# A change to a kernel

A Trainium2 kernel in Tile. Each change is traced through the code before it is run; then its result is given, and at the end why.

## The inputs

From the reference program:

~~~python
D_MODEL = 1024
BATCH = 1
SEQ = 512
DEPTH = 1
CHUNK = 64
N_PREV_CHUNKS = 8
HEAD_DIM = 64
N_HEADS_A = 8
REL_CLIP = 128
N_HEADS_B = 8
N_KV_B = 2
N_IDX_HEADS = 8
IDX_DIM = 64
TOPK_MAX = 256
Q_BLOCK = 128
ROPE_THETA = 500000.0
ROT_DIM = HEAD_DIM // 4
D_FF = 2816
EPS = 1e-6
WIDTH_A = N_HEADS_A * HEAD_DIM
WIDTH_B = N_HEADS_B * HEAD_DIM
WIDTH_KV_B = N_KV_B * HEAD_DIM
SPLIT_SIZES = (WIDTH_A, WIDTH_A, WIDTH_A,
               WIDTH_B, WIDTH_KV_B, WIDTH_KV_B,
               N_IDX_HEADS * IDX_DIM, IDX_DIM,
               N_IDX_HEADS,
               D_MODEL, D_MODEL)
D_IN = sum(SPLIT_SIZES)
N_MIXERS = 2
SB_HEADS = 16
SB_HEAD_DIM = D_MODEL // SB_HEADS
LRU_WIDTH = D_MODEL
LRU_BLOCKS = 16
LRU_BLOCK_W = LRU_WIDTH // LRU_BLOCKS
LRU_C = 8.0
CONV_W = 4
NORM_EPS = 1e-6
_drawn_inputs = setup_inputs
def setup_inputs(seed=0):
    out = dict(first_inputs(seed))
    for name, value in second_inputs(seed + 1).items():
        if name != "x":
            out[name + "_2"] = value
    return out
def setup_inputs(seed=0):
    import zlib
    import numpy as np
    out = dict(_drawn_inputs(seed))
    spreads = {}
    factors = {'n1_g': 4.362,
     'n2_g': 4.548,
     'rel_bias': 4.402,
     'n3_g': 6.512,
     'l0_ff1_norm_2': 6.249,
     'l0_mix_norm_2': 4.459,
     'l0_sb_q_norm_2': 8.0,
     'l0_sb_k_norm_2': 8.0,
     'l0_ff2_norm_2': 8.0}
    for name, (base, spread) in spreads.items():
        noise = np.random.default_rng([zlib.crc32(name.encode()), seed]).standard_normal(out[name].shape)
        drawn = base * np.exp(spread * noise) if base else spread * noise
        out[name] = __import__('jax').numpy.asarray(drawn.astype(out[name].dtype))
    for name, factor in factors.items():
        out[name] = (out[name] * factor).astype(out[name].dtype)
    return out
~~~

## The kernel

This version passes the check below.

~~~python
from contextlib import ExitStack
import numpy as np
import concourse.bass as bass
import concourse.tile as tile
from concourse import mybir
from concourse._compat import with_exitstack
F32 = mybir.dt.float32
F32R = mybir.dt.float32r
AF = mybir.ActivationFunctionType
OP = mybir.AluOpType
PSUM = bass.MemoryType.PSUM
P = 128
S = 512
D = 1024
KD = 8
DFF = 2816
NF = 22
EPS = 1e-6
NEG = -1e30
TAKEN = -3e38
T_QI, T_KI, T_QA, T_KA, T_QB, T_KB, T_GA, T_GB = 0, 4, 5, 9, 13, 17, 18, 26
N_T = 34
VCOLS = 648
VH = 324
G_N1, G_N2, G_N3, G_NF, G_F1, G_MX, G_F2 = range(7)
class Flow:
    def __init__(self):
        self.t = 0
        self.due = []
        self.dense = None
    def at(self, delay, fn):
        self.due.append((self.t + delay, fn))
    def fire(self):
        while True:
            now = [d for d in self.due if d[0] <= self.t]
            if not now:
                return
            self.due = [d for d in self.due if d[0] > self.t]
            for _, fn in now:
                fn()
    def pull(self, n):
        for _ in range(n):
            if self.dense is None or next(self.dense, 0) == 0:
                self.dense = None
                return False
            self.t += 1
            self.fire()
        return True
    def settle(self):
        while self.due:
            self.t += 1
            self.fire()
@with_exitstack
def block_kernel(ctx: ExitStack, tc: tile.TileContext, a, out):
    nc = tc.nc
    dve, act, pe, pool = nc.vector, nc.scalar, nc.tensor, nc.gpsimd
    consts = ctx.enter_context(tc.tile_pool(name="consts", bufs=1))
    wpool = ctx.enter_context(tc.tile_pool(name="wpool", bufs=3))
    slots = ctx.enter_context(tc.tile_pool(name="slots", bufs=NSLOT))
    small = ctx.enter_context(tc.tile_pool(name="small", bufs=8))
    psum = ctx.enter_context(tc.tile_pool(name="psum", bufs=8, space=PSUM))
    if MANUAL is not None:
        ctx.enter_context(tc.manual_schedule(**MANUAL))
    def sl(dt=F32):
        return slots.tile([P, S], dt, name="sl", tag="sl")
    def bank():
        return psum.tile([P, S], F32, name="ps", tag="ps")
    plan = []
    for n in range(2 * NF):
        plan.append((a["f1_in"][n], 1024))
    def out_chunks(w):
        for m in range(KD):
            for k0, nk in ((0, 8), (8, 8), (16, 6)):
                plan.append((w[m][:, k0 * P:(k0 + nk) * P], nk * P))
    def v_chunks(w, half):
        for c0, nk in ((0, 3), (3, 3), (6, 2)):
            plan.append((w[half][:, c0 * VH:(c0 + nk) * VH], nk * VH))
    def sv_chunks(half):
        for c in range(4):
            plan.append((a["sb_v"][half][:, c * 1024:(c + 1) * 1024], 1024))
    out_chunks(a["f1_out"])
    v_chunks(a["mix_v"], 0)
    for n in MIX_HEAD:
        plan.append((a["mix_t"][n], 1024))
    v_chunks(a["mix_v"], 1)
    for n in MIX_BODY:
        plan.append((a["mix_t"][n], 1024))
    for m in range(KD):
        plan.append((a["br"][m][:, :512], 512))
    for m in range(KD):
        plan.append((a["br"][m][:, 512:], 512))
    for m in range(KD):
        plan.append((a["w_out"][m], 1024))
    for n in range(2 * NF):
        plan.append((a["f2_in"][n], 1024))
    out_chunks(a["f2_out"])
    for n in range(2 * NF):
        plan.append((a["f3_in"][n], 1024))
    out_chunks(a["f3_out"])
    for kind, n in SB_ORDER:
        if kind == "v":
            sv_chunks(n)
        else:
            plan.append((a["sb_qk"][n], 1024))
            plan.append((a["sb_qk"][8 + n], 1024))
    for m in range(KD):
        plan.append((a["sb_o"][m], 1024))
    for n in range(2 * NF):
        plan.append((a["f4_in"][n], 1024))
    out_chunks(a["f4_out"])
    raws, ready, taken = [], [], [0]
    def load_ahead():
        while len(raws) < len(plan) and len(raws) < taken[0] + SPLIT_AHEAD + RAW_BUFS:
            src, n = plan[len(raws)]
            raw = wpool.tile([P, 1024], F32, name="wraw", tag="wraw", bufs=RAW_BUFS)
            nc.sync.dma_start(raw[:, :n], src)
            raws.append(raw)
    def split_ahead():
        while len(ready) < len(plan) and len(ready) < taken[0] + SPLIT_AHEAD:
            c = len(ready)
            raw, n = raws[c], plan[c][1]
            wh = wpool.tile([P, 1024], F32R, name="wh", tag="wh", bufs=SPLIT_AHEAD + 1)
            wl = wpool.tile([P, 1024], F32R, name="wl", tag="wl", bufs=SPLIT_AHEAD + 1)
            act.activation(wh[:, :n], raw[:, :n], AF.Copy)
            dve.tensor_tensor(wl[:, :n], raw[:, :n], wh[:, :n].bitcast(F32), op=OP.subtract)
            ready.append((wh, wl))
            raws[c] = None
            load_ahead()
    def weight(src, n):
        c = taken[0]
        assert str(plan[c][0]) == str(src) and plan[c][1] == n, (c, plan[c], src)
        got = ready[c]
        ready[c] = None
        taken[0] = c + 1
        load_ahead()
        return got
    def split(x):
        h = sl(F32R)
        l = sl(F32R)
        act.activation(h, x, AF.Copy)
        dve.tensor_tensor(l, x, h.bitcast(F32), op=OP.subtract)
        return h, l
    def mm3(ps, wh, wl, xh, xl, start, stop):
        pe.matmul(ps, wh, xh, start=start, stop=False)
        pe.matmul(ps, wh, xl, start=False, stop=False)
        pe.matmul(ps, wl, xh, start=False, stop=stop)
    x = [consts.tile([P, S], F32, name=f"x{k}") for k in range(KD)]
    gains = consts.tile([P, 58], F32, name="gains")
    nc.scalar.dma_start(gains, a["gains"])
    raw0 = None
    for k in range(KD):
        (nc.scalar if k % 2 else nc.sync).dma_start(x[k], a["x"][k])
        if k == 1:
            load_ahead()
    cmat = consts.tile([P, 4 * P], F32, name="cmat")
    nc.scalar.dma_start(cmat, a["cmat"])
    ones = cmat[:, 0:P]
    ident = cmat[:, P:2 * P]
    later = cmat[:, 2 * P:3 * P]
    halves = cmat[:, 3 * P:4 * P]
    act.preload_act_table_set("natural_log_exp_and_others")
    def gain(n, k):
        return gains[:, n * 8 + k:n * 8 + k + 1]
    epst = consts.tile([P, 1], F32, name="epst")
    dve.memset(epst, EPS)
    def rsqrt(out_t, ps, scale):
        y = sl()
        act.activation(y, ps, AF.Ln, scale=scale, bias=epst)
        act.activation(y, y, AF.Exp, scale=-0.5)
        t = sl()
        dve.scalar_tensor_tensor(t, y, -0.5 * scale, y, op0=OP.mult, op1=OP.mult)
        dve.scalar_tensor_tensor(t, ps, EPS / scale, t, op0=OP.add, op1=OP.mult)
        dve.scalar_tensor_tensor(out_t, t, 1.5, y, op0=OP.add, op1=OP.mult)
    class Norm:
        def __init__(self):
            self.acc = None
        def add(self, t, scale=1.0):
            if self.acc is None:
                self.acc = sl()
                act.activation(self.acc, t, AF.Square, scale=scale)
            else:
                sq = sl()
                act.activation(sq, t, AF.Square, scale=scale)
                dve.tensor_tensor(self.acc, self.acc, sq, op=OP.add)
        def total(self):
            ps = bank()
            pe.matmul(ps, ones, self.acc, start=True, stop=True)
            return ps
        def rstd(self):
            ps = self.total()
            act.preload_act_table_set("natural_log_exp_and_others")
            r = sl()
            rsqrt(r, ps, 1.0 / D)
            return r
    def scaled_split(t, g):
        h = sl(F32R)
        l = sl(F32R)
        act.activation(h, t, AF.Copy, scale=g)
        dve.scalar_tensor_tensor(l, t, g, h.bitcast(F32), op0=OP.mult, op1=OP.subtract)
        return h, l
    def proj(ps, src, n, xs, k0=0, total=KD):
        wh, wl = weight(src, n)
        nk = n // P
        for k in range(nk):
            c = slice(k * P, (k + 1) * P)
            mm3(ps, wh[:, c], wl[:, c], xs[k0 + k][0], xs[k0 + k][1], k0 + k == 0, k0 + k == total - 1)
            if k == nk - 1:
                split_ahead()
            yield 1
    def run(g):
        for _ in g:
            pass
    def ffn(xs, rstd, w_in, w_out, done, lag=2):
        hid = []
        rs = None
        wait = []
        def finish(pg, pu):
            g = sl()
            dve.tensor_tensor(g, pg, rs, op=OP.mult)
            act.activation(g, g, AF.Silu)
            dve.tensor_tensor(g, pu, g, op=OP.mult)
            hid.append(split(g))
        for f in range(NF):
            pg, pu = bank(), bank()
            run(proj(pg, w_in[2 * f], 1024, xs))
            run(proj(pu, w_in[2 * f + 1], 1024, xs))
            wait.append((pg, pu))
            if f == 0:
                rs = rstd()
            if f + 1 >= lag:
                for w in wait:
                    finish(*w)
                wait = []
        for m in range(KD):
            ps = bank()
            for k0, nk in ((0, 8), (8, 8), (16, 6)):
                run(proj(ps, w_out[m][:, k0 * P:(k0 + nk) * P], nk * P, hid, k0, NF))
            t = sl()
            dve.scalar_tensor_tensor(t, ps, 0.5, rs, op0=OP.mult, op1=OP.mult)
            dve.tensor_tensor(x[m], x[m], t, op=OP.add)
            done(m)
    norm = Norm()
    xs = []
    for k in range(KD):
        xs.append(scaled_split(x[k], gain(G_N1, k)))
        if k < 2:
            split_ahead()
    def rstd1():
        for k in range(KD):
            norm.add(x[k])
        return norm.rstd()
    later_r = consts.tile([P, P], F32R, name="later_r")
    dve.tensor_copy(later_r, later)
    ones_r = consts.tile([P, P], F32R, name="ones_r")
    dve.tensor_copy(ones_r, ones)
    cc = consts.tile([P, KD], F32, name="cc")
    dve.tensor_tensor(cc, gains[:, G_NF * 8:G_NF * 8 + 8], gains[:, G_F1 * 8:G_F1 * 8 + 8], op=OP.mult)
    qg = consts.tile([P, 1], F32, name="qg")
    dve.tensor_scalar(qg, gains[:, 56:57], 0.125, None, op0=OP.mult)
    adm = consts.tile([P, P], F32, name="adm")
    pool.memset(adm, 0.0)
    pool.memset(adm[0:64, 64:128], NEG)
    nrm2 = Norm()
    hs = []
    def done1(m):
        nrm2.add(x[m])
        hs.append(scaled_split(x[m], gain(G_N2, m)))
    ffn(xs, rstd1, a["f1_in"], a["f1_out"], done1, lag=3)
    F = Flow()
    cs = [sl(), sl()]
    nc.scalar.dma_start(cs[0], a["rope"][0])
    nc.scalar.dma_start(cs[1], a["rope"][1])
    turned = [sl(), sl()]
    for t in turned:
        pool.memset(t, 0.0)
    def column_of(r, out_c):
        pt = bank()
        for b in range(4):
            pe.transpose(pt[:, b * P:(b + 1) * P], r[:, b * P:(b + 1) * P], ident)
        for b in range(4):
            dve.tensor_copy(out_c[:, b:b + 1], pt[:, b * P:b * P + 1])
    rcol = consts.tile([P, 4], F32, name="rcol")
    state = {}
    T = {}
    def evac(ps, scale=1.0):
        t = sl()
        if scale == 1.0:
            dve.tensor_tensor(t, ps, state["r"], op=OP.mult)
        else:
            dve.scalar_tensor_tensor(t, ps, scale, state["r"], op0=OP.mult, op1=OP.mult)
        return t
    def rope(t, n):
        r = turned[0]
        turned.reverse()
        for b in (0, 64):
            nc.scalar.dma_start(r[b:b + 8, :], t[b + 8:b + 16, :])
            nc.scalar.dma_start(r[b + 8:b + 16, :], t[b:b + 8, :])
        def finish():
            u = sl()
            dve.tensor_tensor(u, r, cs[1], op=OP.mult)
            dve.tensor_tensor(t, t, cs[0], op=OP.mult)
            dve.tensor_tensor(t, t, u, op=OP.add)
            T[n] = t
        F.at(5, finish)
    def t_tile(n):
        ps = bank()
        yield from proj(ps, a["mix_t"][n], 1024, hs)
        def finish():
            scale = 0.125 if n < T_KI or T_QA <= n < T_KA or T_QB <= n < T_KB else 1.0
            t = evac(ps, scale)
            if n <= T_KI or T_QB <= n <= T_KB:
                F.at(2, lambda: rope(t, n))
            else:
                T[n] = t
        F.at(1, finish)
    vab = [sl() for _ in range(4)]
    vb = consts.tile([P, 4, 136], F32, name="vb")
    wsc = consts.tile([P, 4, 8], F32, name="wsc")
    def v_tile(half):
        pv = [bank() for _ in range(4)]
        for c0, nk in ((0, 3), (3, 3), (6, 2)):
            wh, wl = weight(a["mix_v"][half][:, c0 * VH:(c0 + nk) * VH], nk * VH)
            for b in range(4):
                for k in range(nk):
                    kk = c0 + k
                    hh, hl = hs[kk][0][:, b * P:(b + 1) * P], hs[kk][1][:, b * P:(b + 1) * P]
                    c = slice(k * VH, (k + 1) * VH)
                    pe.matmul(pv[b][:, :VH], hh, wh[:, c], start=kk == 0, stop=False)
                    pe.matmul(pv[b][:, :VH], hh, wl[:, c], start=False, stop=False)
                    pe.matmul(pv[b][:, :VH], hl, wh[:, c], start=False, stop=kk == KD - 1)
                if b == 3:
                    split_ahead()
                yield 1
        def finish():
            for b in range(4):
                r = rcol[:, b:b + 1]
                if half == 0:
                    dve.tensor_scalar(vb[:, b, :], pv[b][:, :136], r, None, op0=OP.mult)
                    dve.tensor_scalar(vab[b][:, :VH - 136], pv[b][:, 136:VH], r, None, op0=OP.mult)
                else:
                    dve.tensor_scalar(vab[b][:, VH - 136:], pv[b][:, :VH], r, None, op0=OP.mult)
            if half == 0:
                dve.tensor_scalar(wsc, vb[:, :, 128:136], 8.0 ** -0.5, None, op0=OP.mult)
        if half == 0:
            state["r"] = nrm2.rstd()
            F.at(6, lambda: column_of(state["r"], rcol))
            F.at(7, finish)
        else:
            F.at(1, finish)
    def head_dense():
        yield from v_tile(0)
        for n in MIX_HEAD:
            yield from t_tile(n)
    ga = {}
    oa, ob = [None] * 4, [None] * 4
    def body_dense():
        yield from v_tile(1)
        for n in MIX_BODY:
            yield from t_tile(n)
        for m in range(KD):
            ps = bank()
            yield from proj(ps, a["br"][m][:, :512], 512, oa, 0, 4)
            def finish(ps=ps, m=m):
                t = sl()
                act.copy(t, ps)
                ga[m] = t
            F.at(1, finish)
    bmask = [adm, None, None, None]
    def scores():
        rl = {}
        items = [(i, h) for i in (3, 2, 1) for h in range(8)]
        def add(i, h, t):
            n = (i + 1) * P
            dve.scalar_tensor_tensor(bmask[i][:, :n], t[:, :n], wsc[:, i, h:h + 1], bmask[i][:, :n],
                                     op0=OP.mult, op1=OP.add)
        prev = None
        for i, h in items:
            n = (i + 1) * P
            if h == 0:
                bmask[i] = sl()
                pool.memset(bmask[i][:, :n], 0.0)
                pool.memset(bmask[i][0:64, n - 64:n], NEG)
            hr = slice((h % 2) * 64, (h % 2) * 64 + 64)
            ps = bank()
            pe.matmul(ps[:, :n], T[T_QI + h // 2][hr, i * P:(i + 1) * P], T[T_KI][hr, :n], start=True, stop=True)
            t = sl()
            act.activation(t[:, :n], ps[:, :n], AF.Relu)
            if prev is not None:
                add(*prev)
            prev = (i, h, t)
            yield 1
        add(*prev)
        yield 1
    def topk():
        for i in (3, 2, 1):
            n = (i + 1) * P
            sc = bmask[i]
            for _ in range(16):
                m8 = small.tile([P, 8], F32, name="m8")
                dve.max(m8, sc[:, :n])
                yield 1
                dve.match_replace(sc[:, :n], m8, sc[:, :n], TAKEN)
                yield 1
            dve.tensor_scalar(sc[:, :n], sc[:, :n], 0.5 * TAKEN, NEG, op0=OP.is_gt, op1=OP.mult)
            yield 1
    def attention(heads, per_step):
        items = [(h, i) for h in range(len(heads)) for i in range(4)]
        live = {}
        pts = {}
        def front(h, i):
            q, kt, hr, v_of, add_of, emit = heads[h]
            n = (i + 1) * P
            ps = bank()
            pe.matmul(ps[:, :n], q()[hr, i * P:(i + 1) * P], kt()[hr, :n], start=True, stop=True)
            s = sl()
            mx = small.tile([P, 1], F32, name="mx")
            sm = small.tile([P, 1], F32, name="sm")
            dve.tensor_tensor_reduce(s[:, :n], ps[:, :n], add_of(i), -1.0, 3e38, OP.add, OP.min, mx)
            act.activation(s[:, :n], s[:, :n], AF.Exp, bias=mx, scale=-1.0, accum_out=sm)
            live[h, i] = (s, sm)
        def norm_(h, i):
            s, sm = live[h, i]
            n = (i + 1) * P
            dve.reciprocal(sm, sm)
            act.activation(s[:, :n], s[:, :n], AF.Copy, scale=sm)
        def turn(h, i):
            s, _ = live.pop((h, i))
            pt = bank()
            for j in range(i + 1):
                pe.transpose(pt[:, j * P:(j + 1) * P], s[:, j * P:(j + 1) * P], ident)
            if i == 0:
                pts[h] = slots.tile([P, S], F32, name="sl", tag="sl"), sl(), sl(), sl()
            for j in range(i + 1):
                act.copy(pts[h][j][:, i * P:(i + 1) * P], pt[:, j * P:(j + 1) * P])
        def back(h):
            q, kt, hr, v_of, add_of, emit = heads[h]
            po = bank()
            pt = pts.pop(h)
            for j in range(4):
                pe.matmul(po[:, j * P:], v_of(j), pt[j][:, j * P:], start=j == 0, stop=j == 3)
            emit(po, hr)
        for t in range(len(items) + 3):
            if t < len(items):
                front(*items[t])
            if 2 <= t < len(items) + 2:
                turn(*items[t - 2])
            if t >= 3 and items[t - 3][1] == 3:
                back(items[t - 3][0])
            for _ in range(per_step):
                next(tk, 0)
            yield 1
            if t < len(items):
                norm_(*items[t])
    def emitter(store, n):
        box = {}
        def emit(po, hr):
            if "o" not in box:
                box["o"] = sl()
                act.copy(box["o"][hr, :], po[hr, :])
            else:
                act.copy(box["o"][hr, :], po[hr, :])
                store[n] = split(box["o"])
        return emit
    bias = {}
    def bias_of(h):
        bias[h] = sl()
        nc.gpsimd.dma_start(bias[h], a["bias"][h])
        pool.memset(bias[h][0:64, S - 64:S], NEG)
    heads_a, heads_b = [], []
    for n in range(4):
        ea, eb = emitter(oa, n), emitter(ob, n)
        for g in range(2):
            h = 2 * n + g
            hr = slice(g * 64, g * 64 + 64)
            def add_a(i, h=h):
                if i == 0 and h + 2 < 8:
                    bias_of(h + 2)
                return bias[h][:, S - (i + 1) * P:]
            heads_a.append((lambda n=n: T[T_QA + n], lambda n=n: T[T_KA + n], hr,
                            lambda j, n=n: vab[j][:, n * P:(n + 1) * P], add_a, ea))
            heads_b.append((lambda n=n: T[T_QB + n], lambda: T[T_KB], hr, lambda j: vb[:, j, 0:128],
                            lambda i: bmask[i][:, :(i + 1) * P], eb))
    F.dense = head_dense()
    while F.pull(1):
        pass
    F.dense = body_dense()
    F.pull(3)
    bias_of(0)
    bias_of(1)
    credit = 0.0
    def weave(side, rate):
        nonlocal credit
        for _ in side:
            credit += rate
            k = int(credit)
            credit -= k
            F.pull(k)
    weave(scores(), RATE_SC)
    while T_KA not in T:
        F.pull(1)
    F.pull(2)
    tk = topk()
    weave(attention(heads_a + heads_b, 3), RATE_AB)
    while F.pull(1):
        pass
    F.settle()
    mg = []
    def gates(m):
        if m < KD:
            for t in (T[T_GB + m], T[T_GA + m]):
                act.activation(t, t, AF.Sigmoid)
    gates(0)
    gates(1)
    for m in range(KD):
        pb = bank()
        run(proj(pb, a["br"][m][:, 512:], 512, ob, 0, 4))
        gates(m + 2)
        sa, sb = T.pop(T_GA + m), T.pop(T_GB + m)
        pool.tensor_tensor(sa, ga[m], sa, op=OP.mult)
        dve.tensor_tensor(sb, pb, sb, op=OP.mult)
        dve.tensor_tensor(sa, sa, sb, op=OP.add)
        mg.append(split(sa))
    norm = Norm()
    xs = []
    for m in range(KD):
        ps = bank()
        run(proj(ps, a["w_out"][m], 1024, mg))
        dve.tensor_tensor(x[m], ps, x[m], op=OP.add)
        norm.add(x[m])
        xs.append(scaled_split(x[m], gain(G_N3, m)))
    nf, nf1 = Norm(), Norm()
    ys = []
    def done2(m):
        nf.add(x[m])
        nf1.add(x[m], gain(G_NF, m))
        ys.append(scaled_split(x[m], cc[:, m:m + 1]))
    ffn(xs, norm.rstd, a["f2_in"], a["f2_out"], done2)
    def rstd_pair():
        r = nf.rstd()
        ps = nf1.total()
        m1 = sl()
        dve.tensor_tensor(m1, ps, r, op=OP.mult)
        dve.tensor_tensor(m1, m1, r, op=OP.mult)
        r2 = sl()
        rsqrt(r2, m1, 1.0 / D)
        dve.tensor_tensor(r2, r2, r, op=OP.mult)
        state["nf"] = r
        return r2
    nx = Norm()
    zs = []
    def done3(m):
        nx.add(x[m])
        zs.append(scaled_split(x[m], gain(G_MX, m)))
    def ffn3_norm():
        r2 = rstd_pair()
        for m in range(KD):
            dve.scalar_tensor_tensor(x[m], x[m], gain(G_NF, m), state["nf"], op0=OP.mult, op1=OP.mult)
        return r2
    ffn(ys, ffn3_norm, a["f3_in"], a["f3_out"], done3)
    F = Flow()
    v = [[None, None] for _ in range(4)]
    rcol2 = consts.tile([P, 4], F32, name="rcol2")
    Q, K = {}, {}
    def sv_tile(half):
        pv = [bank() for _ in range(4)]
        for c in range(4):
            wh, wl = weight(a["sb_v"][half][:, c * 1024:(c + 1) * 1024], 1024)
            for b in range(4):
                for k in range(2):
                    kk = c * 2 + k
                    hh, hl = zs[kk][0][:, b * P:(b + 1) * P], zs[kk][1][:, b * P:(b + 1) * P]
                    cl = slice(k * S, (k + 1) * S)
                    pe.matmul(pv[b], hh, wh[:, cl], start=kk == 0, stop=False)
                    pe.matmul(pv[b], hh, wl[:, cl], start=False, stop=False)
                    pe.matmul(pv[b], hl, wh[:, cl], start=False, stop=kk == KD - 1)
                    if b == 3 and k == 1:
                        split_ahead()
                    yield 1
        def finish():
            for b in range(4):
                v[b][half] = sl()
                dve.tensor_scalar(v[b][half], pv[b], rcol2[:, b:b + 1], None, op0=OP.mult)
        F.at(1, finish)
    def qk_tile(n, which, g):
        ps = bank()
        yield from proj(ps, a["sb_qk"][n], 1024, zs)
        if "r2" not in state:
            state["r2"] = nx.rstd()
            F.at(7, lambda: column_of(state["r2"], rcol2))
        def first():
            t = sl()
            dve.tensor_tensor(t, ps, state["r2"], op=OP.mult)
            sq = sl()
            act.activation(sq, t, AF.Square)
            F.at(3, lambda: second(t, sq))
        def second(t, sq):
            pm = bank()
            pe.matmul(pm, halves, sq, start=True, stop=True)
            rs = sl()
            rsqrt(rs, pm, 1.0 / 64)
            dve.scalar_tensor_tensor(t, t, g, rs, op0=OP.mult, op1=OP.mult)
            which[n % 8] = t
        F.at(1, first)
    def sb_dense():
        for kind, n in SB_ORDER:
            if kind == "v":
                yield from sv_tile(n)
            else:
                yield from qk_tile(n, Q, qg)
                yield from qk_tile(8 + n, K, gains[:, 57:58])
    COLS = {0: (0, 0), 1: (1, 0), 3: (1, 384), 2: (2, 0)}
    os_ = [None] * KD
    def stick():
        live = {}
        o = {}
        def front(h):
            q, k = Q[h // 2], K[h // 2]
            hr = slice((h % 2) * 64, (h % 2) * 64 + 64)
            pz = [bank() for _ in range(3)]
            for sb in (0, 1, 3, 2):
                b, c = COLS[sb]
                w = S - sb * P
                pe.matmul(pz[b][:, c:c + w], k[hr, sb * P:(sb + 1) * P], q[hr, sb * P:], start=True, stop=True)
            return pz
        def soft(pz):
            lb, sh, slo = [], [], []
            ls = []
            for b in range(3):
                w = 256 if b == 2 else S
                l = sl()
                act.activation(l[:, :w], pz[b][:, :w], AF.Abs)
                act.activation(l[:, :w], l[:, :w], AF.Exp, scale=-1.0)
                act.activation(l[:, :w], l[:, :w], AF.Ln, bias=1.0)
                t = sl()
                dve.scalar_tensor_tensor(t[:, :w], pz[b][:, :w], 0.0, l[:, :w], op0=OP.min, op1=OP.subtract)
                lb.append(t)
                dve.scalar_tensor_tensor(l[:, :w], pz[b][:, :w], 0.0, l[:, :w], op0=OP.max, op1=OP.add)
                for sb in range(4):
                    if COLS[sb][0] == b:
                        d = l[:, COLS[sb][1]:COLS[sb][1] + P]
                        pool.affine_select(d, d, pattern=[[1, P]], compare_op=OP.is_gt, fill=0.0,
                                           base=0, channel_multiplier=-1)
                ls.append(l)
            for b in range(3):
                w = (S, 384, 256)[b]
                hh, ll = sl(F32R), sl(F32R)
                act.activation(hh[:, :w], ls[b][:, :w], AF.Copy)
                dve.tensor_tensor(ll[:, :w], ls[b][:, :w], hh[:, :w].bitcast(F32), op=OP.subtract)
                sh.append(hh)
                slo.append(ll)
            return lb, ls, sh, slo
        def middle(sp, sh, slo):
            pc = [bank() for _ in range(3)]
            for sb in (0, 1, 3, 2):
                b, c = COLS[sb]
                for j in range(sb, 4):
                    bj, cj = COLS[j]
                    w = S - j * P
                    dst = pc[b][:, c + (j - sb) * P:c + (j - sb) * P + w]
                    if w == P:
                        pe.matmul(dst, later if j == sb else ones, sp[bj][:, cj:cj + w], start=j == sb, stop=True)
                        continue
                    m = later_r if j == sb else ones_r
                    for part in (sh, slo):
                        pe.matmul(dst, m, part[bj][:, cj:cj + w], start=j == sb and part is sh, stop=False)
            return pc
        def weights(lb, pc):
            for b in range(3):
                w = 256 if b == 2 else S
                dve.tensor_tensor(lb[b][:, :w], lb[b][:, :w], pc[b][:, :w], op=OP.subtract)
                act.activation(lb[b][:, :w], lb[b][:, :w], AF.Exp)
                for sb in range(4):
                    if COLS[sb][0] == b:
                        d = lb[b][:, COLS[sb][1]:COLS[sb][1] + P]
                        pool.affine_select(d, d, pattern=[[1, P]], compare_op=OP.is_gt, fill=0.0,
                                           base=0, channel_multiplier=-1)
        def back(h, lb):
            n = h // 2
            hr = slice((h % 2) * 64, (h % 2) * 64 + 64)
            po = bank()
            for sb in range(4):
                b, c = COLS[sb]
                w = S - sb * P
                pe.matmul(po[:, sb * P:], v[sb][n // 4][:, (n % 4) * P:(n % 4 + 1) * P], lb[b][:, c:c + w],
                          start=sb == 0, stop=sb == 3)
            if h % 2 == 0:
                o[n] = sl()
            act.copy(o[n][hr, :], po[hr, :])
            if h % 2:
                os_[n] = split(o.pop(n))
        H = 16
        for t in range(H + 2):
            if t < H:
                while min(t // 2 + 1, 7) not in K and F.pull(1):
                    pass
                while t // 2 not in K:
                    F.t += 1
                    F.fire()
                pz = front(t)
                live[t] = soft(pz)
            yield 1
            if 1 <= t <= H:
                lb, ls, sh, slo = live[t - 1]
                pc = middle(ls, sh, slo)
                weights(lb, pc)
                live[t - 1] = lb
            yield 1
            if t >= 2:
                while v[0][(t - 2) // 8] is None and F.pull(1):
                    pass
                back(t - 2, live.pop(t - 2))
            yield 1
    F.dense = sb_dense()
    while 0 not in K:
        F.pull(1)
    credit = 0.0
    weave(stick(), RATE_SB)
    while F.pull(1):
        pass
    F.settle()
    norm = Norm()
    xs = []
    for m in range(KD):
        ps = bank()
        run(proj(ps, a["sb_o"][m], 1024, os_))
        dve.tensor_tensor(x[m], ps, x[m], op=OP.add)
        norm.add(x[m])
        xs.append(scaled_split(x[m], gain(G_F2, m)))
    def done4(m):
        nc.sync.dma_start(out[m], x[m])
    ffn(xs, norm.rstd, a["f4_in"], a["f4_out"], done4)
NSLOT = 70
RAW_BUFS = 4
SPLIT_AHEAD = 2
MANUAL = dict(engines={mybir.EngineType.PE, mybir.EngineType.Activation, mybir.EngineType.SP})
RATE_SC = 1.4
RATE_AB = 3.6
RATE_SB = 2.7
MIX_HEAD = [T_KI, 0, 1, 2, 3]
MIX_BODY = [T_QA, T_KA, T_QA + 1, T_KA + 1, T_QA + 2, T_KA + 2, T_QA + 3, T_KA + 3, T_QB, T_QB + 1, T_QB + 2,
            T_QB + 3, T_KB] + list(range(T_GA, T_GA + 16))
SB_ORDER = [("q", 0), ("v", 0), ("q", 1), ("q", 2), ("q", 3), ("q", 4), ("q", 5), ("v", 1), ("q", 6), ("q", 7)]
def _tiles(w, order=None):
    kk, n = w.shape
    t = w.reshape(kk // P, P, n // P, P).transpose(2, 1, 0, 3).reshape(n // P, P, kk)
    return np.ascontiguousarray(t if order is None else t[order])
def _cols(w, half):
    n = w.shape[1]
    return np.ascontiguousarray(w.reshape(KD, P, n // half, half).transpose(2, 1, 0, 3).reshape(n // half, P, KD * half))
def _rope_consts():
    inv = np.power(np.float32(500000.0), -np.arange(0, 16, 2, dtype=np.float32) / np.float32(16))
    ang = np.arange(S, dtype=np.float32)[None, :] * inv.astype(np.float32)[:, None]
    c = np.ones((P, S), np.float32)
    s = np.zeros((P, S), np.float32)
    for b in (0, 64):
        c[b:b + 16] = np.concatenate([np.cos(ang)] * 2)
        s[b:b + 16] = np.concatenate([-np.sin(ang), np.sin(ang)])
    return np.stack([c, s]).astype(np.float32)
def _const_mats():
    i = np.arange(P)
    ones = np.ones((P, P), np.float32)
    ident = np.eye(P, dtype=np.float32)
    later = (i[:, None] > i[None, :]).astype(np.float32)
    halves = (i[:, None] // 64 == i[None, :] // 64).astype(np.float32)
    return np.concatenate([ones, ident, later, halves], axis=1)
def _layout(inp):
    g = lambda n: np.asarray(inp[n])
    r = {}
    r["x"] = np.ascontiguousarray(g("x")[0].T.reshape(KD, P, S))
    cols = [g("n1_g")[0], g("n2_g")[0], g("n3_g")[0], g("nf_g"), g("l0_ff1_norm_2"), g("l0_mix_norm_2"),
            g("l0_ff2_norm_2")]
    cols = [c.reshape(KD, P).T for c in cols]
    cols += [np.concatenate([g(n)] * 2)[:, None] for n in ("l0_sb_q_norm_2", "l0_sb_k_norm_2")]
    r["gains"] = np.ascontiguousarray(np.concatenate(cols, axis=1))
    r["cmat"] = _const_mats()
    r["rope"] = _rope_consts()
    pair = np.stack([np.arange(NF), NF + np.arange(NF)], axis=1).ravel()
    for n, wi, wo in (("f1", g("ffn1_w_in")[0], g("ffn1_w_out")[0]), ("f2", g("ffn2_w_in")[0], g("ffn2_w_out")[0]),
                      ("f3", g("l0_ff1_w_in_2"), g("l0_ff1_w_out_2")), ("f4", g("l0_ff2_w_in_2"), g("l0_ff2_w_out_2"))):
        r[n + "_in"] = _tiles(wi, pair)
        r[n + "_out"] = _tiles(wo)
    w = g("w_in")[0]
    ofs = np.cumsum([0, 512, 512, 512, 512, 128, 128, 512, 64, 8, 1024, 1024])
    qa, ka, va, qb, kb, vb, qi, ki, wi, ga, gb = (np.arange(ofs[i], ofs[i + 1]) for i in range(11))
    perm = np.concatenate([np.concatenate([np.arange(h * 64, h * 64 + 64), np.arange((h + 4) * 64, (h + 5) * 64)])
                           for h in range(4)])
    r["mix_t"] = _tiles(w[:, np.concatenate([qi, ki, ki, qa, ka, qb[perm], kb, ga, gb])])
    r["mix_v"] = _cols(w[:, np.concatenate([vb, wi, va])], VH)
    q = np.arange(P)[:, None]
    c = np.arange(S)[None, :]
    r["bias"] = np.ascontiguousarray(g("rel_bias")[0][:, np.clip(384 + q - c, -128, 128) + 128])
    br = [_tiles(g("w_branch_a")[0]), _tiles(g("w_branch_b")[0][perm])]
    r["br"] = np.ascontiguousarray(np.concatenate(br, axis=2))
    r["w_out"] = _tiles(g("w_out")[0])
    wq = g("l0_sb_w_qkv_2")
    r["sb_qk"] = _tiles(wq[:, :2048])
    r["sb_v"] = _cols(wq[:, 2048:], S)
    r["sb_o"] = _tiles(g("l0_sb_w_o_2"))
    return r
def kernel(**inputs):
    import concourse.bacc as bacc
    from concourse.bass_utils import run_bass_kernel_spmd as run
    arrays = _layout(inputs)
    nc = bacc.Bacc("TRN2", target_bir_lowering=False, num_devices=1)
    aps = {n: nc.dram_tensor(f"in_{n}_dram", v.shape, mybir.dt.from_np(v.dtype), kind="ExternalInput").ap()
           for n, v in arrays.items()}
    out = nc.dram_tensor("out_0_dram", (KD, P, S), F32, kind="ExternalOutput").ap()
    with tile.TileContext(nc) as tc:
        block_kernel(tc, aps, out)
    r = run(nc, [{f"in_{n}_dram": v for n, v in arrays.items()}], core_ids=[0])
    o = r.results[0]["out_0_dram"].reshape(D, S)
    return np.ascontiguousarray(o.T).reshape(1, S, D)
~~~

## The check

Each version is built for the chip and then run in the instruction-level simulator with its race detector on. The run must end, and the outputs must be finite and agree with the reference within bounds. A version can fail by a data race, a semaphore race, a deadlock, NaN or inf, wrong values, a read of memory that it has not written, or a refusal by the build. The simulator fills memory that was never written with NaN and refuses most reads of bytes that still belong to an earlier tile. Tile gives a tile its slot at its first write; tiles of one tag take their slots in the order in which the code first writes them, while other ready work may be reordered; a deadlock over slots is found when the kernel is built.

## Change 1, to the kernel above

~~~diff
--- before.py
+++ after.py
@@ -40,11 +40,13 @@
                 fn()
     def pull(self, n):
         for _ in range(n):
-            if self.dense is None or next(self.dense, 0) == 0:
-                self.dense = None
-                return False
+            got = 0 if self.dense is None else next(self.dense, 0)
             self.t += 1
             self.fire()
+            if got == 0:
+                self.dense = None
+            if got != 1:
+                return False
         return True
     def settle(self):
         while self.due:
@@ -109,14 +111,14 @@
         plan.append((a["f4_in"][n], 1024))
     out_chunks(a["f4_out"])
     raws, ready, taken = [], [], [0]
-    def load_ahead():
-        while len(raws) < len(plan) and len(raws) < taken[0] + SPLIT_AHEAD + RAW_BUFS:
+    def load_ahead(most=SPLIT_AHEAD + RAW_BUFS):
+        while len(raws) < len(plan) and len(raws) < taken[0] + most:
             src, n = plan[len(raws)]
             raw = wpool.tile([P, 1024], F32, name="wraw", tag="wraw", bufs=RAW_BUFS)
             nc.sync.dma_start(raw[:, :n], src)
             raws.append(raw)
-    def split_ahead():
-        while len(ready) < len(plan) and len(ready) < taken[0] + SPLIT_AHEAD:
+    def split_ahead(most=SPLIT_AHEAD):
+        while len(ready) < len(plan) and len(ready) < taken[0] + most:
             c = len(ready)
             raw, n = raws[c], plan[c][1]
             wh = wpool.tile([P, 1024], F32R, name="wh", tag="wh", bufs=SPLIT_AHEAD + 1)
@@ -147,11 +149,10 @@
     x = [consts.tile([P, S], F32, name=f"x{k}") for k in range(KD)]
     gains = consts.tile([P, 58], F32, name="gains")
     nc.scalar.dma_start(gains, a["gains"])
-    raw0 = None
+    load_ahead(1)
     for k in range(KD):
-        (nc.scalar if k % 2 else nc.sync).dma_start(x[k], a["x"][k])
-        if k == 1:
-            load_ahead()
+        nc.sync.dma_start(x[k], a["x"][k])
+    load_ahead()
     cmat = consts.tile([P, 4 * P], F32, name="cmat")
     nc.scalar.dma_start(cmat, a["cmat"])
     ones = cmat[:, 0:P]
@@ -241,14 +242,12 @@
             done(m)
     norm = Norm()
     xs = []
+    split_ahead(1)
     for k in range(KD):
         xs.append(scaled_split(x[k], gain(G_N1, k)))
-        if k < 2:
-            split_ahead()
-    def rstd1():
-        for k in range(KD):
-            norm.add(x[k])
-        return norm.rstd()
+    split_ahead()
+    for k in range(KD):
+        norm.add(x[k])
     later_r = consts.tile([P, P], F32R, name="later_r")
     dve.tensor_copy(later_r, later)
     ones_r = consts.tile([P, P], F32R, name="ones_r")
@@ -265,7 +264,7 @@
     def done1(m):
         nrm2.add(x[m])
         hs.append(scaled_split(x[m], gain(G_N2, m)))
-    ffn(xs, rstd1, a["f1_in"], a["f1_out"], done1, lag=3)
+    ffn(xs, norm.rstd, a["f1_in"], a["f1_out"], done1)
     F = Flow()
     cs = [sl(), sl()]
     nc.scalar.dma_start(cs[0], a["rope"][0])
@@ -608,6 +607,17 @@
             else:
                 yield from qk_tile(n, Q, qg)
                 yield from qk_tile(8 + n, K, gains[:, 57:58])
+        for m in range(EARLY):
+            early.append((bank(), weight(a["sb_o"][m], 1024)))
+            split_ahead()
+            for k in range(7):
+                while os_[k] is None:
+                    yield 2
+                ps, (wh, wl) = early[m]
+                c = slice(k * P, (k + 1) * P)
+                mm3(ps, wh[:, c], wl[:, c], *os_[k], k == 0, False)
+                yield 1
+    early = []
     COLS = {0: (0, 0), 1: (1, 0), 3: (1, 384), 2: (2, 0)}
     os_ = [None] * KD
     def stick():
@@ -721,8 +731,14 @@
     norm = Norm()
     xs = []
     for m in range(KD):
-        ps = bank()
-        run(proj(ps, a["sb_o"][m], 1024, os_))
+        if m < EARLY:
+            ps, (wh, wl) = early[m]
+            c = slice(7 * P, 8 * P)
+            mm3(ps, wh[:, c], wl[:, c], *os_[7], False, True)
+            split_ahead()
+        else:
+            ps = bank()
+            run(proj(ps, a["sb_o"][m], 1024, os_))
         dve.tensor_tensor(x[m], ps, x[m], op=OP.add)
         norm.add(x[m])
         xs.append(scaled_split(x[m], gain(G_F2, m)))
@@ -736,6 +752,7 @@
 RATE_SC = 1.4
 RATE_AB = 3.6
 RATE_SB = 2.7
+EARLY = 2
 MIX_HEAD = [T_KI, 0, 1, 2, 3]
 MIX_BODY = [T_QA, T_KA, T_QA + 1, T_KA + 1, T_QA + 2, T_KA + 2, T_QA + 3, T_KA + 3, T_QB, T_QB + 1, T_QB + 2,
             T_QB + 3, T_KB] + list(range(T_GA, T_GA + 16))
~~~

### Trace

1. The diff, hunk by hunk.
- `Flow.pull`: ticks and fires once even when the generator ends; it returns False on any yield other than 1 and clears `dense` only on 0.
- `load_ahead(most)`, `split_ahead(most)`: a limit argument; tags `wraw` (4 slots), `wh` and `wl` (`bufs=SPLIT_AHEAD + 1`, so 3 each).
- Prologue: one weight load, then all eight `x[k]` loads on the sync queue, then the remaining loads.
- First norm: `split_ahead(1)`, eight `scaled_split`, `split_ahead()`, then the squares; `rstd1` is gone.
- First `ffn`: `norm.rstd`, with `lag` going from 3 to 2.
- `sb_dense`: a tail of `EARLY = 2` output tiles. Each keeps a PSUM bank and a weight pair, runs k = 0..6, and yields 2 while `os_[k]` is None.
- Final `sb_o` loop: for m < 2 it runs only k = 7 from the kept bank and weights.
- `EARLY = 2`.

2. `pull`. On exhaustion `next(self.dense, 0)` gives 0; `self.t += 1` and `self.fire()` run, then `dense` becomes None and False is returned. The one extra tick fires callbacks that were due anyway: the last `t_tile` of `head_dense` registers `F.at(1, finish)` in the same `next` that ends the generator, and its `ps` has been fully written in program order. A yield of 2 gives False with `dense` kept. `while F.pull(1)` after `weave(stick(), ...)` cannot stop early on a 2, because all of `os_` is set by then. This closes.

3. Prologue loads. Could the fifth raw load block x behind it? Sync order is raw0, x0..x7, raw1, raw2, raw3, raw4, raw5. raw4 needs the slot of raw0, which the split of chunk 0 frees. That split reads raw0 and writes `wh`; it needs no later sync load. All x loads stand ahead of raw4. `split_ahead(1)` creates chunk 0 because 0 < 0 + 1, and its inner `load_ahead()` finds `len(raws)` = 6 = 0 + 2 + 4 and adds nothing. The later `split_ahead()` adds chunk 1. `raws[1]` exists under that name. This closes.

4. First norm and `lag=2`. Squares now precede the ffn: one `acc` and passing `sq` slots. In the ffn, f = 0 takes two banks, the norm one more, f = 1 two more: 5 of 8. `rs` is set at f == 0, before `finish` runs at f = 1. `norm.rstd` reads `self.acc`, which was written earlier. `ones` comes from `cmat`, loaded on the scalar queue ahead. This closes.

5. When does the early tail run? The main dense stream has 16 `qk_tile` of 8 yields and two `sv_tile` of 32 yields, 192 in all. In `stick`, at t = 12, `while min(t // 2 + 1, 7) not in K and F.pull(1)` asks for K[7], which is the last dense tile. So by the start of t = 12 the generator is in the tail with m = 0. At that point back(9) was called at t = 11, so `os_[0..4]` exist. K[7] needs `first` at +1 and `second` at +3 after it, four ticks, which k = 0..3 supply. k = 5 then waits for back(11) at t = 13, k = 6 for back(13) at t = 15.

6. Trip at t = 15. After back(13) the third `yield 1` returns to `weave`, with credit 2.7 added, so `F.pull(k)` has k of 2 or 3. The first pull runs m = 0, k = 6 and yields 1. The second pull enters m = 1: `early.append((bank(), weight(a["sb_o"][m], 1024)))`, then `split_ahead()`, then k = 0. So the second tail's split is emitted during t = 15. `os_[7]` is made by `back(15, ...)` at t = 17, through `act.copy(o[n][hr, :], po[hr, :])` and `split`, both on the scalar engine and both emitted later.

7. Which `wh` slots are live then? Let c be the chunk of `sb_o[0]`. After the last qk tile, `taken[0]` = c and `len(ready)` = c + 2 (chunks c and c + 1 are split).
- m = 0: `weight` makes `taken` c + 1; `split_ahead` creates chunk c + 2, in the slot of c - 1, whose last matmul is already emitted. Live: c, c + 1, c + 2, which is all 3 slots.
- m = 1: `weight` makes `taken` c + 2; `len(ready)` = c + 3 < c + 4, so `split_ahead` creates chunk c + 3. It needs a fourth slot, unless c, c + 1 or c + 2 has been released.

Is c released after k = 6? No: the final loop reads it, `ps, (wh, wl) = early[m]` and `mm3(ps, wh[:, c], wl[:, c], *os_[7], False, True)` with columns 7·128 to 8·128. Chunk c + 1 is also held for its own k = 7, and c + 2 is first read at m = 2 after that. No slot is free.

8. Does the wait on the slot form a cycle? The write of chunk c + 3 is `act.activation(wh[:, :n], raw[:, :n], AF.Copy)`. `MANUAL` lists PE, Activation and SP, and `tc.manual_schedule(**MANUAL)` keeps those engines in written order, which is how its name and use read. The Trainium skill states that the ScalarE queue is strict FIFO, so an activation held in front holds all behind it.
- Activation of `wh` for c + 3 waits for the release of c.
- The release of c waits for the k = 7 matmul of `early[0]`.
- That matmul reads `os_[7]`, produced by scalar-engine copies emitted at t = 17, behind the held activation.

The cycle is closed. At t = 16 and t = 17 the scalar engine also owes head 15's weight exponentials, which stand behind it as well.

9. Would the same split have been harmless if it came later? Had m = 1 begun only after t = 17, `os_[7]` would stand ahead of the held activation and PE could reach k = 7 without needing c + 3. Step 6 rules this out: the gate on entering m = 1 is `os_[6]`, set at t = 15, and the pulls at that yield number at least two. Two more heads are still to come back.

10. Remaining places. PSUM: two early banks leave six for `pz` (3), `pc` (3) and `po` (1). These rotate, with each `pz` read by `soft` before `middle` writes `pc` in program order, so no cycle shows there. Accumulation: `early[m]` starts with `k == 0`, and the last `mm3` has start False and stop True on the same bank, which is kept whole for that tile, so the sums agree with the full projection. The assert in `weight` holds, since `sb_o[0]` and `sb_o[1]` stand next in `plan` after the last qk tiles, and m = 2 follows with chunk c + 2.

11. Weighing. The prologue, `pull` and the norm move close. The deciding fault is the third-slot limit: two weight pairs are held across the tail while look-ahead still keeps two more, four pairs for three `wh` slots. The scalar engine stalls on chunk c + 3 before it can produce `os_[7]`. It does not depend on run timing, only on emission order and slot count, so the slot deadlock should be found at build. The one softening doubt is whether the scheduler could pass the held activation, which manual order on Activation speaks against. The forecast is a deadlock.

Verdict before the run: it deadlocks (chance of passing: 5 in 100).

### Result

The version deadlocked.

~~~text
DeadlockException: Deadlock detected!
Tile wraw_13113 (needed by I-13114, InstDMACopy from kernel.py::118) is waiting for a slot of tag 'wraw' (without tag= or offset=, a tile's tag is its name) of pool 'wpool' (bufs=4); all of that tag's slots are held by wraw_12443, wraw_12489, wraw_12608, wraw_12734.
Tile wh_13115 (needed by I-13117, InstActivation from kernel.py::126) is waiting for a slot of tag 'wh' (without tag= or offset=, a tile's tag is its name) of pool 'wpool' (bufs=3); all of that tag's slots are held by wh_12603, wh_12729, wh_12736.
If the tiles on a line above must be live at the same time, raise bufs= for their tag or give some of them another tag.
  line 825, in kernel: with tile.TileContext(nc) as tc:
~~~

## Trying a fix

Steps 7 and 8 found this fault: wh_13115 is chunk c + 3's split, and wh_12603, wh_12729, wh_12736 are chunks c, c + 1, c + 2 in the 3 slots. wraw_13113 waits only behind that unsplit chunk. The split must follow the k = 7 products.

~~~diff
--- before.py
+++ after.py
@@ -610,5 +610,5 @@
         for m in range(EARLY):
             early.append((bank(), weight(a["sb_o"][m], 1024)))
-            split_ahead()
+            split_ahead(SPLIT_AHEAD - m)
             for k in range(7):
                 while os_[k] is None:
~~~

At m = 1 the limit is 1, so no chunk past c + 2 is split and three pairs fit. The final loop's split_ahead() makes c + 3 after the k = 7 products of early[0]. One raw load waits on SP meanwhile, with nothing behind it that the heads need. PSUM holds 2 early banks plus at most 3 unread ones. No SBUF is added. The remaining risk is a fault hidden behind the build stop. Chance of passing: 88 in 100.

The patched version passed the check.

The run confirms that limiting the split at m = 1 cures the deadlock; the patched version was not run on a chip. The two early tiles stay; what is given up is chunk c + 3's split ahead inside the tail. "The split must follow the k = 7 products" is too strong: a fourth slot in `wh` and `wl` would also break the cycle, though it takes 8 KiB more per partition and the printed tiles already fill about 203 KiB of the roughly 208 KiB that the Trainium skill's page on SBUF gives as usable. With three slots, the split need only be written behind the scalar work that makes `os_[7]`, as step 9 says. No other place shows the slip.

## Why change 1 failed

The deciding rule comes from the code: a split written on an in-order engine may not wait for a slot whose last read needs work written behind it. Here `bufs=SPLIT_AHEAD + 1` allows one pair in use besides the look-ahead, and Activation is in `MANUAL`. In the first kernel `proj` emits every product that reads a pair before its `split_ahead()`, so the slot's release never depended on later scalar work.

On a chip. The build stops while the instructions are being ordered, so no program exists and nothing reaches a chip.

The trace in hindsight. Steps 6 to 8 decided it, and the result settles the cause they reached.

Step 6 is false in "both on the scalar engine": `split` runs `act.activation` for h and `dve.tensor_tensor` for l. Step 8 is false in "At t = 16 and t = 17 the scalar engine also owes head 15's weight exponentials": `weights` runs only for `1 <= t <= H`, so head 15's come at t = 16 alone. Neither touches the cycle.

Step 8 rested on a guess about `manual_schedule`; the reported slot wait and the pass of the patched version are consistent with it. Step 11's "should be found at build" is settled. No second fault showed.

To carry over. When a change keeps weight tiles for a later use, count kept plus looked-ahead tiles against `bufs`. If they exceed it, check whether the split that waits is written, on an in-order engine, before the work that the kept tiles' last read needs.
